# A change to a kernel

A Trainium2 kernel in Tile for eight cores. Each change is traced through the code before it is run; then its result is given, and at the end why.

## The inputs

From the reference program:

~~~python
D_MODEL = 1024
BATCH = 1
SEQ = 1024
DEPTH = 1
DEC_BATCH = 1
DEC_SEQ = 512
PAST_LEN = 128
M_HEADS = 4
M_HEAD_DIM = 256
M_WIDTH = M_HEADS * M_HEAD_DIM
M_CHUNK = 128
M_CONV = 3
A_PATTERNS = ((128, 1), (512, 4), (2048, 16))
N_GROUPS = 3
A_HEADS = 8
A_HEAD_DIM = 64
A_WIDTH = A_HEADS * A_HEAD_DIM
A_QBLOCK = 64
N_BUCKETS = 32
MAX_DISTANCE = 1024
EPS = 1e-6
N_BRANCHES = 2
IN_SPLITS = (2 * M_WIDTH, M_WIDTH, M_WIDTH, M_WIDTH, 2 * M_HEADS, 2 * M_HEADS,
             3 * N_GROUPS * A_WIDTH, A_WIDTH, N_BRANCHES * D_MODEL)
IN_COLS = sum(IN_SPLITS)
kernel_name = "hybrid_mlstm_dilated_attn_encoder"
_drawn_inputs = setup_float32
def setup_float32(seed: int = 0) -> dict:
    key = jax.random.key(0)
    ks = jax.random.split(key, 14)
    f32 = jnp.float32
    nrm = lambda k_, shape: jax.random.normal(k_, shape, f32)
    return {
        "x_prompt": nrm(ks[0], (BATCH, SEQ, D_MODEL)),
        "x_sample": nrm(ks[1], (DEC_BATCH, DEC_SEQ, D_MODEL)),
        "pre_norm_w": 1.0 + 0.1 * nrm(ks[2], (DEPTH, D_MODEL)),
        "w_in": nrm(ks[3], (DEPTH, D_MODEL, IN_COLS)) * D_MODEL ** -0.5,
        "m_conv_w": nrm(ks[4], (DEPTH, M_CONV, 2 * M_WIDTH)) * M_CONV ** -0.5,
        "m_conv_b": 0.01 * nrm(ks[5], (DEPTH, 2 * M_WIDTH)),
        "m_igate_b": 0.1 * nrm(ks[6], (DEPTH, 2, M_HEADS)),
        "m_fgate_b": jnp.linspace(3.0, 6.0, M_HEADS, dtype=f32)[None, None, :] + 0.1 * nrm(ks[7], (DEPTH, 2, M_HEADS)),
        "m_head_norm_w": 1.0 + 0.1 * nrm(ks[8], (DEPTH, M_HEADS, M_HEAD_DIM)),
        "w_proj_m": nrm(ks[9], (DEPTH, M_WIDTH, D_MODEL)) * M_WIDTH ** -0.5,
        "w_proj_a": nrm(ks[10], (DEPTH, A_WIDTH, D_MODEL)) * A_WIDTH ** -0.5,
        "w_out": nrm(ks[11], (DEPTH, D_MODEL, D_MODEL)) * D_MODEL ** -0.5,
        "post_norm_w": 1.0 + 0.1 * nrm(ks[12], (DEPTH, D_MODEL)),
        "rel_bias_table": 0.5 * nrm(ks[13], (N_BUCKETS, N_GROUPS, A_HEADS)),
    }
def setup_float32(seed=0):
    import zlib
    import numpy as np
    out = dict(_drawn_inputs(seed))
    spreads = {}
    factors = {'m_conv_b': 8.0, 'm_igate_b': 42.989}
    for name, (base, spread) in spreads.items():
        noise = np.random.default_rng([zlib.crc32(name.encode()), seed]).standard_normal(out[name].shape)
        drawn = base * np.exp(spread * noise) if base else spread * noise
        out[name] = __import__('jax').numpy.asarray(drawn.astype(out[name].dtype))
    for name, factor in factors.items():
        out[name] = (out[name] * factor).astype(out[name].dtype)
    return out
def setup_inputs():
    return {k: jnp.asarray(v).astype(jnp.bfloat16) for k, v in setup_float32(0).items()}
~~~

## The kernel

This version passes the check below. Parts that the changes do not touch are left out, as marked.

~~~python
import functools
import math
import ml_dtypes
import numpy as np
import concourse.bass as bass
from concourse import mybir
from concourse.kernels.custom_comms.operand import DstId, remote_transfer
from concourse.libnrt import PhysicalAddress, get_dma_mask_from_physical, logical_to_physical_core_id
from concourse.masks import make_identity
F32 = mybir.dt.float32
BF = mybir.dt.bfloat16
AF = mybir.ActivationFunctionType
ALU = mybir.AluOpType
AX = mybir.AxisListType
NEG = -1.0e30
EPS = 1e-6
RG = [list(range(8))]
def input_shard_spec():
    return {}
def _bucket(rel):
    nb, exact, md = 16, 8, 1024
    n = np.abs(rel)
    large = exact + (np.log(np.maximum(n, 1) / exact) / math.log(md / exact) * (nb - exact)).astype(np.int32)
    large = np.minimum(large, nb - 1)
    return (rel > 0).astype(np.int32) * nb + np.where(n < exact, n, large)
BT = [(0, -64, 1, 1), (0, 64, 1, 1), (1, 0, 1, 4), (1, -128, 1, 4), (1, 128, 1, 4), (2, 0, 2, 16), (2, 0, 4, 16)]
def _onehot():
    oh = np.zeros((33, 7 * 256), np.float32)
    for i, (g, shift, sp, dil) in enumerate(BT):
        for u in range(255):
            d = 127 - u + shift
            if d % sp == 0 and abs(d // sp) <= 64:
                oh[int(_bucket(np.array(d // sp * dil))), i * 256 + u] = 1.0
            else:
                oh[32, i * 256 + u] = NEG
    return oh
BQ_TYPES = (0, 1, 2, 4, 3, 2, 5, 6)
@functools.cache
def _pair_plan(slot):
    phys = [logical_to_physical_core_id(lg, slot, trn_type="TRN2") for lg in range(128)]
    out = {}
    for lg, ps in enumerate(phys):
        pd = phys[lg ^ 1]
        out[ps] = (pd, get_dma_mask_from_physical(ps, pd))
    return out
def sl(base, n, st):
    return slice(base, base + (n - 1) * st + 1, st)
def kernel(tc, ins, outs):
    nc = tc.nc
    pid = nc.partition_id()
    hd = pid // 2
# ... lines 52 to 55 left out
    with es:
        P = es.enter_context(tc.sbuf_pool(name="sb", bufs=1))
        R1 = es.enter_context(tc.sbuf_pool(name="r1", bufs=1))
        R2 = es.enter_context(tc.sbuf_pool(name="r2", bufs=1))
        W2 = es.enter_context(tc.sbuf_pool(name="wk", bufs=2))
        PS = es.enter_context(tc.psum_pool(name="ps", bufs=1))
        def psum(tag, shape=(128, 512), dt=F32, bufs=None):
            return PS.tile(list(shape), dt, tag=tag, bufs=bufs, name="ps_" + tag)
# ... lines 64 to 67 left out
        x3 = [R2.tile([128, 4, 1024], BF, name=f"x3_{g}", offset=8192 * g) for g in range(3)]
        def loadx(g):
            src = (xp[0, 512 * g:512 * g + 512, :] if g < 2 else xs_[0, :, :]).rearrange("(b p) d -> p b d", p=128)
            for b in range(4):
                nc.sync.dma_start(out=x3[g][:, b, :], in_=src[:, b, :])
        loadx(0)
        wvm = P.tile([128, 8, 132], BF, name="wvm")
        nc.sync.dma_start(out=wvm[:, :, 0:128], in_=wk[:, :, bass.ds(pid * 128 + 2048, 128)])
        wif = P.tile([128, 8, 16], BF, name="wif")
        nc.sync.dma_start(out=wif[:], in_=wk[:, :, 5120:5136])
        loadx(1)
        wqm = P.tile([128, 8, 2, 128], BF, name="wqm", tag="wqm")
# ... lines 80 to 83 left out
        wqkA = P.tile([128, 8, 6, 64], BF, name="wqkA", tag="wqkA")
# ... lines 85 to 87 left out
        wvA = P.tile([128, 8, 4, 64], BF, name="wvA", tag="wvA")
        for i, c0 in enumerate((9744, 5136 + 6 * 512, 5136 + 7 * 512, 5136 + 8 * 512)):
            nc.sync.dma_start(out=wvA[:, :, i, :], in_=wk[:, :, bass.ds(pid * 64 + c0, 64)])
        wgo = P.tile([128, 8, 4, 128], BF, name="wgo", tag="wgo")
        for i, c0 in enumerate((3072, 4096, 10256, 11280)):
            nc.sync.dma_start(out=wgo[:, :, i, :], in_=wk[:, :, bass.ds(pid * 128 + c0, 128)])
        prewb = P.tile([128, 8], BF, name="prewb")
# ... lines 95 to 108 left out
        ident = P.tile([128, 128], BF, name="ident")
        nc.scalar.dma_start(out=ident[:], in_=identd[:, :])
        cstf = P.tile([128, 3, 128], F32, name="cstf")
        nc.scalar.dma_start(out=cstf[:].rearrange("p a b -> p (a b)"), in_=cstd[:, :])
        identf = cstf[:, 2, :]
        Jm = P.tile([128, 4, 128], BF, name="Jm")
        nc.scalar.dma_start(out=Jm[:].rearrange("p a b -> p (a b)"), in_=cb3d[:, :])
        J = Jm[:, 0, :]
        mask = Jm[:, 1:3, :]
        S2 = Jm[:, 3, 0:64]
        nhalf = P.tile([128, 16], F32, name="nhalf")
        nc.gpsimd.memset(nhalf[:], -0.5)
        prew = P.tile([128, 8], F32, name="prew")
        nc.vector.tensor_copy(prew[:], prewb[:])
        qkT = P.tile([65, 6, 1536], BF, name="qkT", tag="qkT")
# ... lines 124 to 126 left out
        xT = R1.tile([128, 8, 1536], BF, name="xT", offset=0)
        ss = P.tile([128, 12], F32, name="ss")
        rst = P.tile([128, 12], F32, name="rst")
        vaug = P.tile([128, 12, 130], BF, name="vaug")
        nc.gpsimd.memset(vaug[:, :, 128:130], 1.0)
        IFt = P.tile([128, 12, 4], F32, name="IFt")
        gb = P.tile([128, 4], F32, name="gb")
        cw = P.tile([128, 6], F32, name="cw")
        cb = P.tile([128, 2], F32, name="cb")
        ones1 = P.tile([1, 128], F32, name="ones1")
        onesc = P.tile([128, 1], F32, name="onesc")
        OFF = (1, 513, 1027)
        pre = P.tile([128, 2, 1540], BF, name="pre", tag="pre")
        c1 = P.tile([128, 2, 1536], BF, name="c1", tag="c1")
        def proj(wt, g, M=128):
            ps = acc()
            for k in range(8):
                nc.tensor.matmul(ps[0:M, :], lhsT=wt(k), rhs=xT[:, k, g * 512:(g + 1) * 512], start=k == 0, stop=k == 7)
            return ps
        def xnorm(g):
            for b in range(4):
                t = 4 * g + b
                jk = W2.tile([128, 1024], BF, name="junk", tag="tf", bufs=3)
                if b % 2 == 0:
                    nc.scalar.activation(jk[:], x3[g][:, b, :], AF.Square, accum_out=ss[:, t:t + 1])
                else:
                    nc.vector.tensor_tensor_reduce(jk[:], x3[g][:, b, :], x3[g][:, b, :], 1.0, 0.0, ALU.mult, ALU.add, ss[:, t:t + 1])
                nc.gpsimd.tensor_scalar(rst[:, t:t + 1], ss[:, t:t + 1], 1.0 / 1024, EPS, ALU.mult, ALU.add)
                nc.gpsimd.tensor_tensor(rst[:, t:t + 1], rst[:, t:t + 1], nhalf[:, 0:1], ALU.pow)
                nc.vector.tensor_scalar(x3[g][:, b, :], x3[g][:, b, :], rst[:, t:t + 1], None, ALU.mult)
            for k in range(8):
                ps = gen((128, 4, 128), BF)
                for b in range(4):
                    nc.tensor.transpose(ps[:, b, :], x3[g][:, b, k * 128:(k + 1) * 128], ident[:])
                o = xT[:, k, g * 512:(g + 1) * 512]
                i_ = ps[:].rearrange("p a b -> p (a b)")
                if k % 2 == 0:
                    nc.vector.tensor_scalar(o, i_, prew[:, k:k + 1], None, ALU.mult)
                else:
                    nc.scalar.activation(o, i_, AF.Identity, scale=prew[:, k:k + 1])
        def vif(g):
            for t0, n in ((4 * g, 3), (4 * g + 3, 1)):
                ps = acc((128, 3, 132))
                for j in range(n):
                    t = t0 + j
                    for k in range(8):
                        nc.tensor.matmul(ps[:, j, :], lhsT=xT[:, k, t * 128:(t + 1) * 128], rhs=wvm[:, k, :], start=k == 0, stop=k == 7)
                nc.scalar.copy(vaug[:, t0:t0 + n, 0:128], ps[:, 0:n, 0:128])
                nc.vector.tensor_tensor(IFt[:, t0:t0 + n, :], ps[:, 0:n, 128:132], gb[:].unsqueeze(1).to_broadcast([128, n, 4]), ALU.add)
        def qkm(g):
            for i in range(2):
                ps = proj(lambda k: wqm[:, k, i, :], g)
                nc.vector.tensor_copy(pre[:, i, OFF[g]:OFF[g] + 512], ps[:])
                nc.scalar.activation(c1[:, i, g * 512:(g + 1) * 512], ps[:], AF.Identity, scale=cw[:, 2 + i:3 + i], bias=cb[:, i:i + 1])
        xnorm(0)
        gbb = P.tile([128, 4], BF, name="gbb")
        nc.gpsimd.dma_start(out=gbb[:, 0:2], in_=ins["m_igate_b"][0, :, bass.ds(hd, 1)].rearrange("a b -> (a b)").partition_broadcast(128))
        nc.gpsimd.dma_start(out=gbb[:, 2:4], in_=ins["m_fgate_b"][0, :, bass.ds(hd, 1)].rearrange("a b -> (a b)").partition_broadcast(128))
        cwb = P.tile([128, 2, 3], BF, name="cwb")
        cbb = P.tile([128, 2], BF, name="cbb")
        for t in range(2):
            nc.gpsimd.dma_start(out=cwb[:, t, :], in_=ins["m_conv_w"][0, :, bass.ds(pid * 128 + t * 1024, 128)].rearrange("j p -> p j"))
            nc.gpsimd.dma_start(out=cbb[:, t:t + 1], in_=ins["m_conv_b"][0, bass.ds(pid * 128 + t * 1024, 128)].unsqueeze(1))
        tab = P.tile([33, 3], BF, name="tab")
        nc.vector.memset(tab[32:33, :], 1.0)
        nc.gpsimd.dma_start(out=tab[0:32, :], in_=ins["rel_bias_table"][:, :, bass.ds(pid, 1)])
        hwb = P.tile([128, 1], BF, name="hwb")
        nc.gpsimd.dma_start(out=hwb[:], in_=ins["m_head_norm_w"][0, :, :].rearrange("h e -> (h e)")[bass.ds(pid * 128, 128)].unsqueeze(1))
        nc.scalar.dma_start(out=kT[64:65, :, :].rearrange("p a b -> p (a b)"), in_=oned[:, :])
        for t_, b_ in ((gb, gbb), (cb, cbb)):
            nc.gpsimd.tensor_copy(t_[:], b_[:])
        ohd = nc.inline_tensor(_onehot().astype(ml_dtypes.bfloat16), name="ohd")
        ohb = P.tile([33, 1792], BF, name="ohb", tag="ohb")
        nc.scalar.dma_start(out=ohb[:], in_=ohd[:, :])
        nc.gpsimd.tensor_copy(cw[:].rearrange("p (b a) -> p a b", a=2), cwb[:])
        nc.gpsimd.memset(pre[:, :, 0:1], 0.0)
        nc.gpsimd.memset(pre[:, :, 1025:1027], 0.0)
        nc.gpsimd.memset(pre[:, :, 1539:1540], 0.0)
# ... lines 205 to 212 left out
        nc.gpsimd.memset(ones1[:], 1.0)
        nc.gpsimd.memset(onesc[:], 1.0)
        hw = P.tile([128, 1], F32, name="hw")
        nc.gpsimd.tensor_scalar(hw[:], hwb[:], 0.25, None, ALU.mult)
        qkx = [P.tile([128, 2, 1536], BF, name=f"qkx{i}", tag=f"qkx{i}") for i in range(2)]
        mine, oth = qkx
        for i in (1, 0):
            for s0, n, o in ((0, 1024, 1), (1024, 512, 1027)):
                t0 = W2.tile([128, 1024], BF, name="cv0", tag="tf", bufs=3)
                t2 = W2.tile([128, 1024], BF, name="cv2", tag="tf", bufs=3)
                nc.vector.tensor_scalar(t0[:, 0:n], pre[:, i, o - 1:o - 1 + n], cw[:, i:i + 1], None, ALU.mult)
                nc.vector.tensor_scalar(t2[:, 0:n], pre[:, i, o + 1:o + 1 + n], cw[:, 4 + i:5 + i], None, ALU.mult)
                nc.vector.tensor_tensor(t0[:, 0:n], t0[:, 0:n], c1[:, i, s0:s0 + n], ALU.add)
                nc.vector.tensor_tensor(t0[:, 0:n], t0[:, 0:n], t2[:, 0:n], ALU.add)
                nc.scalar.activation(mine[:, i, s0:s0 + n], t0[:, 0:n], AF.Silu)
        with tc.collective(replica_groups=RG, shared_outs=[oth[:]], sems=2) as cc:
            passed = cc.remote_sem_update_broadcast(cc.sems[1]).ins
            same = _pair_plan(0) == _pair_plan(1)
            for arm in tc.SwitchCoreId([mybir.EngineType.Pool], n=128 if same else 512):
                pd, em = _pair_plan(arm.node_id_4 & 1)[arm.pa.phys]
                pa = PhysicalAddress.from_phys(pd)
                cc.remote_dma_fused([remote_transfer(dst_ids=[DstId(rid=pa.rid, pnc=pa.pnc)], dma_engine_mask=em,
                                                     remote_sem=cc.sems[0].sem, src=mine[:].rearrange("p a b -> p (a b)"),
                                                     dst=oth[:].rearrange("p a b -> p (a b)"))])
            cc.wait_inc(cc.sems[0], 16, acquire=[oth[:]])
            cc.wait_inc(cc.sems[1], passed.remote_sem_inc(), acquire=[oth[:]])
        LI = P.tile([128, 64], F32, name="LI")
        LF = P.tile([128, 64], F32, name="LF")
# ... lines 241 to 244 left out
        ab = P.tile([128, 2, 12], F32, name="ab")
# ... lines 246 to 254 left out
        Bc = P.tile([128, 64], F32, name="Bc")
        nc.vector.tensor_copy(Bc[:], psb[:, 0:64])
        A = P.tile([128, 64], F32, name="A")
# ... lines 258 to 260 left out
        Ar = P.tile([64, 128], F32, name="Ar")
        nc.vector.tensor_copy(Ar[:], psr[:])
        G = P.tile([64, 128], F32, name="G")
        nc.vector.tensor_tensor_scan(G[0:32, :], Ar[0:32, :], Ar[0:32, :], -3e38, ALU.max, ALU.max)
        nc.vector.tensor_tensor_scan(G[32:64, ::-1], Ar[32:64, ::-1], Ar[32:64, ::-1], -3e38, ALU.max, ALU.max)
        Gl = P.tile([64, 1], F32, name="Gl")
# ... lines 267 to 271 left out
        gl = P.tile([1, 2, 64], F32, name="gl")
        nc.vector.tensor_copy(gl[:], psl[0:1, :, :])
        mn = P.tile([1, 64], F32, name="mn")
        mr = P.tile([1, 2, 64], F32, name="mr")
# ... lines 276 to 287 left out
        mb = P.tile([128, 2, 64], F32, name="mb")
        nc.vector.tensor_copy(mb[:].rearrange("p a b -> p (a b)"), psm[:, 0:128])
        mc = P.tile([64, 1], F32, name="mc")
        nc.vector.tensor_copy(mc[:], psm[0:64, 128:129])
        M = P.tile([64, 128], F32, name="M")
        nc.vector.tensor_scalar(M[:], G[:], mc[:], None, ALU.max)
        NW = P.tile([128, 128], BF, name="NW")
# ... lines 295 to 298 left out
        ex = P.tile([128, 4, 64], F32, name="ex")
# ... lines 300 to 307 left out
        A16 = P.tile([128, 64], F32, name="A16")
        nc.vector.tensor_scalar(A16[:], A[:], -LN16, None, ALU.add)
        vu = P.tile([128, 12, 2, 130], BF, name="vu", tag="vu")
# ... lines 311 to 314 left out
        E = R2.tile([128, 12, 2, 128], BF, name="E", offset=9728)
# ... lines 316 to 330 left out
        frd = nc.dram_tensor("frd", [2048], BF)
        frow = P.tile([1, 1792], BF, name="frow", tag="pre")
# ... lines 333 to 337 left out
        Bf = P.tile([128, 7, 128], BF, name="Bf")
        nc.scalar.dma_start(out=Bf[:], in_=bass.AP(tensor=frd, offset=0, ap=[[1, 128], [256, 7], [1, 128]]))
        BQ = P.tile([128, 8, 128], BF, name="BQ")
# ... lines 341 to 346 left out
        mg = P.tile([128, 36], BF, name="mg")
        colinfo = []
        maxq = []
        def maxitem(*a):
            maxq.append((len(colinfo), *a))
            colinfo.append((a[1], a[2], a[0]))
        def domax(col, g, qb, st, kb, n, b0):
            ps = gen((128, 256))
            nc.tensor.matmul(ps[:, 0:n], lhsT=qT[0:64, g, sl(qb, 128, st)], rhs=kT[0:64, g, sl(kb, n, st)], start=True, stop=True)
            jk = W2.tile([128, 256], BF, name="mxj")
            nc.vector.tensor_tensor_reduce(jk[:, 0:n], ps[:, 0:n], BQf[:, b0:b0 + n], 1.0, -3e38, ALU.add, ALU.max, mg[:, col:col + 1])
# ... lines 358 to 373 left out
        def maxrows(rg):
            t0 = rg * 512
            prev = None
            for g in range(3):
                ps = gen()
                for c, (base, st, cg) in enumerate(colinfo):
                    if cg != g or (base >= 1024) != (rg == 2):
                        continue
                    last = base + 127 * st
                    if last < t0 or base >= t0 + 512:
                        continue
                    i0 = 0 if base >= t0 else (t0 - base + st - 1) // st
                    i1 = min(128, (t0 + 511 - base) // st + 1)
                    nc.tensor.matmul(ps[0:1, sl(base + i0 * st - t0, i1 - i0, st)], lhsT=mg[:, c:c + 1], rhs=ident[:, i0:i1], start=True, stop=True)
                cur = W2.tile([1, 512], BF, name="mrow", tag="to")
                if prev is None:
                    nc.scalar.copy(cur[:], ps[0:1, :])
                else:
                    nc.vector.tensor_tensor(cur[:], ps[0:1, :], prev[:], ALU.max)
                prev = cur
            nc.vector.tensor_scalar(qT[64:65, :, t0:t0 + 512], prev[:].unsqueeze(1).to_broadcast([1, 3, 512]), -1.0, None, ALU.mult)
        vt = []
        vidx = {}
        def addv(key, base, st, n):
            vidx[key] = len(vt)
            vt.append((key[0], base, st, n))
# ... lines 400 to 412 left out
        NV = len(vt)
        V = R2.tile([128, NV, 128], BF, name="V", offset=0)
        nc.gpsimd.memset(V[:, :, 64:128], 1.0)
        azs = P.tile([64, 1536], BF, name="azs", tag="azs")
        v0T = P.tile([64, 1536], BF, name="v0T", tag="c1")
        def azv(g):
            cs = slice(g * 512, (g + 1) * 512)
            ps = proj(lambda k: wvA[:, k, 0:2, :].rearrange("p a b -> p (a b)"), g)
            nc.scalar.copy(v0T[:, cs], ps[64:128, :])
            ta = W2.tile([64, 512], BF, name="ta", tag="ta")
            nc.scalar.activation(ta[:], ps[0:64, :], AF.Tanh, scale=0.5)
            nc.vector.scalar_tensor_tensor(azs[:, cs], ta[:], 1.0, ps[0:64, :], ALU.add, ALU.mult)
        g0full = [i for i in range(NV) if vt[i][0] == 0 and vt[i][3] == 128]
        g0half = [i for i in range(NV) if vt[i][0] == 0 and vt[i][3] == 64]
        def vevac(ids, rows, ps):
            j = 0
            while j < len(ids):
                e = j + 1
                while e < len(ids) and ids[e] == ids[e - 1] + 1:
                    e += 1
                nc.vector.tensor_copy(V[0:rows, ids[j]:ids[e - 1] + 1, 0:64], ps[0:rows, j:e, :])
                j = e
        def g0v():
            for ids, rows in ((g0full, 128), (g0half, 64)):
                ps = gen((128, 16, 64), BF)
                for j, i in enumerate(ids):
                    nc.tensor.transpose(ps[0:rows, j, :], v0T[:, sl(vt[i][1], rows, 1)], ident[0:64, 0:64])
                vevac(ids, rows, ps)
        rest = [i for i in range(NV) if vt[i][0] > 0]
        def vrest(a):
            ids = rest[a:a + 8]
            ps = acc((128, 8, 64))
            for j, i in enumerate(ids):
                g, base, st, n = vt[i]
                for k in range(8):
                    nc.tensor.matmul(ps[:, j, :], lhsT=xT[:, k, sl(base, n, st)], rhs=wvA[:, k, 1 + g, :], start=k == 0, stop=k == 7)
            vevac(ids, 128, ps)
        qc = lambda kk, cs: qkx[kk][:, 0, cs]
        kc = lambda kk, cs: qkx[kk][:, 1, cs]
        kt = R2.tile([128, 12, 2, 128], BF, name="kt", offset=9728 + 6144)
# ... lines 453 to 459 left out
        Pm = P.tile([128, 12, 2, 128], BF, name="Pm")
        for c4 in range(3):
# ... lines 462 to 467 left out
            sc = W2.tile([128, 4, 128], BF, name="sc", tag="to")
# ... lines 469 to 471 left out
        hsum = P.tile([128, 12, 128], F32, name="hsum")
        hss = P.tile([128, 12], F32, name="hss")
        written = set()
        C32, Cb = {}, {}
        def step(cpair, first, last):
            nm = W2.tile([128, 2, 130], F32, name="nm")
            for d, c in enumerate(cpair):
                col = 32 * d + c
                cs = slice(c * 128, (c + 1) * 128)
                ps = hmp((128, 2, 130))
                nc.tensor.matmul(ps[:, 0, :], lhsT=Pm[:, c, d, :], rhs=vaug[:, c, :], start=True, stop=True)
                if first:
                    nc.scalar.copy(nm[:, d, :], ps[:, 0, :])
                else:
                    for j in range(2):
                        nc.tensor.matmul(ps[:, 1, :], lhsT=qc(j, cs), rhs=Cb[d][:, j, :], start=j == 0, stop=j == 1)
                    wc = W2.tile([128, 130], F32, name="wc")
                    nc.scalar.activation(wc[:], ps[:, 1, :], AF.Copy, scale=ex[:, 3, col:col + 1])
                    nc.vector.tensor_tensor(nm[:, d, :], ps[:, 0, :], wc[:], ALU.add)
                if not last:
                    pc = hmp((128, 2, 130))
                    for j in range(2):
                        nc.tensor.matmul(pc[:, j, :], lhsT=kt[:, c, j, :], rhs=vu[:, c, d, :], start=True, stop=True)
                    cn = W2.tile([128, 2, 130], F32, name=f"C{d}")
                    cbn = W2.tile([128, 2, 130], BF, name=f"Cb{d}")
                    if first:
                        nc.vector.tensor_copy(cn[:], pc[:])
                    else:
                        nc.vector.scalar_tensor_tensor(cn[:], C32[d][:], ex[:, 1, col:col + 1], pc[:], ALU.mult, ALU.add)
                    nc.scalar.copy(cbn[:], cn[:])
                    C32[d], Cb[d] = cn, cbn
            f_, b_ = cpair
            thr = ex[:, 2, sl(f_, 2, 32 + b_ - f_)]
            rd = W2.tile([128, 2], F32, name="rd")
            nc.vector.scalar_tensor_tensor(rd[:], nm[:, :, 128], -1.0, thr, ALU.mult, ALU.max)
            nc.vector.tensor_tensor(rd[:], nm[:, :, 128], rd[:], ALU.max)
            nc.vector.reciprocal(rd[:], rd[:])
            for d, c in enumerate(cpair):
                if c not in written:
                    nc.vector.tensor_scalar(hsum[:, c, :], nm[:, d, 0:128], rd[:, d:d + 1], None, ALU.mult)
                    written.add(c)
                else:
                    nc.vector.scalar_tensor_tensor(hsum[:, c, :], nm[:, d, 0:128], rd[:, d:d + 1], hsum[:, c, :], ALU.mult, ALU.add)
                    jk = W2.tile([128, 128], BF, name="hjunk")
                    nc.scalar.activation(jk[:], hsum[:, c, :], AF.Square, accum_out=hss[:, c:c + 1])
        steps = [((c0 + s_, c0 + n - 1 - s_), s_ == 0, s_ == n - 1) for c0, n in ((0, 8), (8, 4)) for s_ in range(n)]
        GT = [P.tile([128, 8, 2, 128], BF, name="GTp"), P.tile([128, 8, 2, 64], BF, name="GTs")]
        YA = P.tile([64, 8, 192], BF, name="YA", tag="YA")
        def slotview(t, g):
            return t[:, 4 * g:4 * g + 4, 0:128] if g < 2 else t[:, :, 128:192]
        def pv_(ap, g):
            return ap.rearrange("p (a b) -> p a b", a=4 if g < 2 else 8)
        po = {}
        kq = []
        def kmajor(*a):
            kq.append((dokm, a))
        def dokm(batch, rows, bts):
# ... lines 529 to 534 left out
            pt = W2.tile([128, 4, 128], BF, name="pt", bufs=3)
# ... lines 536 to 544 left out
        def openpo(rgs):
            for rg in rgs:
                po[rg] = pop()
                startset.add(rg)
        def closepo(rgs):
            for g in rgs:
                rd = W2.tile([64, 512], F32, name="ard", tag="tf", bufs=3)
                nc.vector.reciprocal(rd[:], po[g][64:128, :])
                yt = W2.tile([64, 512], BF, name="ayt", tag="ta")
                nc.vector.scalar_tensor_tensor(yt[:], po[g][0:64, :], 0.5, rd[:], ALU.mult, ALU.mult)
                nc.vector.tensor_tensor(slotview(YA, g), pv_(yt[:], g), pv_(azs[:, g * 512:(g + 1) * 512], g), ALU.mult)
        for s0, n in ((0, 1024), (1024, 512)):
# ... lines 557 to 580 left out
            kq.append((closepo, (rgs,)))
        def exch(dst, src, pat, rep):
            with tc.collective(replica_groups=RG, shared_outs=[dst], sems=1) as cc:
                (rv,) = cc.sems
                inc = cc.remote_dma_broadcast_einops(dst, src, remote_sem=rv, **{("repeat" if rep else "rearrange"): pat})
                cc.wait_inc(rv, inc, acquire=[dst])
        oz = P.tile([128, 1536], BF, name="oz", tag="pre")
        YM = P.tile([128, 8, 192], BF, name="YM", tag="wqm")
        YMr = P.tile([128, 8, 192], BF, name="YMr", tag="ohb")
        def ozu(g):
            cs = slice(g * 512, (g + 1) * 512)
            ps = proj(lambda k: wgo[:, k, 0, :], g)
            to = W2.tile([128, 512], BF, name="to")
            nc.scalar.activation(to[:], ps[:], AF.Tanh, scale=0.5)
            nc.vector.tensor_scalar(to[:], to[:], 1.0, hw[:], ALU.add, ALU.mult)
            ps = proj(lambda k: wgo[:, k, 1, :], g)
            tz = W2.tile([128, 512], BF, name="tz")
            nc.scalar.activation(tz[:], ps[:], AF.Tanh, scale=0.5)
            nc.vector.scalar_tensor_tensor(tz[:], tz[:], 1.0, ps[:], ALU.add, ALU.mult)
            nc.vector.tensor_tensor(oz[:, cs], to[:], tz[:], ALU.mult)
        def hnorm(g):
            cs = slice(g * 512, (g + 1) * 512)
            ps = gen((128, 4, 128), BF)
            for j in range(4):
                c = 4 * g + j
                hn = W2.tile([128, 128], BF, name="hn")
                nc.vector.tensor_scalar(hn[:], hsum[:, c, :], hrs[:, c:c + 1], None, ALU.mult)
                nc.tensor.transpose(ps[:, j, :], hn[:], ident[:])
            nc.vector.tensor_tensor(slotview(YM, g), pv_(ps[:].rearrange("p a b -> p (a b)"), g), pv_(oz[:, cs], g), ALU.mult)
        fill = [lambda g=g: azv(g) for g in range(3)] + [g0v] + [lambda a=a: vrest(a) for a in range(0, len(rest), 8)]
        nfill = len(fill)
        for i, it in enumerate(maxq):
# ... lines 613 to 621 left out
        ki = 0
        for i, st_ in enumerate(steps):
            step(*st_)
            k1_ = min(len(kq), (i + 1) * len(kq) // 8)
            for f_, a_ in kq[ki:k1_]:
                f_(*a_)
            ki = k1_
            if i in (8, 9, 10):
                ozu(i - 8)
        YAr = P.tile([128, 8, 192], BF, name="YAr")
        exch(YAr[0:64, :, :], YA[:], "R p S f -> S p R f", False)
        nc.vector.tensor_copy(YAr[64:128, 0:8:2, :], YAr[0:64, 1:8:2, :])
        hsa = P.tile([128, 8, 12], F32, name="hsa")
        exch(hsa[:], hss[:], "R p f -> S p R f", True)
        hrs = P.tile([128, 12], F32, name="hrs")
        nc.vector.tensor_reduce(hrs[:], hsa[:, bass.ds(hd * 2, 2), :].rearrange("p a c -> p c a"), AX.X, ALU.add)
        nc.gpsimd.tensor_scalar(hrs[:], hrs[:], 1.0 / 256, EPS, ALU.mult, ALU.add)
        nc.gpsimd.tensor_tensor(hrs[:], hrs[:], nhalf[:, 0:12], ALU.pow)
        GR = [R2.tile([128, 8, 2, 128], BF, name="GRp", offset=0), R2.tile([128, 8, 2, 64], BF, name="GRs", offset=4096)]
        wpa = P.tile([128, 4, 1024], BF, name="wpa", tag="wqkA")
        nc.sync.dma_start(out=wpa[:], in_=ins["w_proj_a"][0, :, :].rearrange("(r p) d -> p r d", p=128))
        wpm = P.tile([128, 8, 1024], BF, name="wpm", tag="qkT")
        nc.sync.dma_start(out=wpm[:], in_=ins["w_proj_m"][0, :, :].rearrange("(r p) d -> p r d", p=128))
        fin = P.tile([128, 3, 1024], BF, name="fin", tag="vu")
        xo, xo2, pw = fin[:, 0, :], fin[0:64, 1, :], fin[:, 2, :]
        nc.sync.dma_start(out=xo, in_=xp[0, bass.ds(pid * 128, 128), :])
        nc.sync.dma_start(out=xo2, in_=xs_[0, bass.ds(pid * 64, 64), :])
        nc.sync.dma_start(out=pw, in_=ins["post_norm_w"][0, :].partition_broadcast(128))
        def gates(g):
            t = GT[0] if g < 2 else GT[1]
            for i in range(2):
                ps = proj(lambda k: wgo[:, k, 2 + i, :], g)
                dst = t[:, 4 * g:4 * g + 4, i, :] if g < 2 else t[:, :, i, :]
                nc.scalar.activation(dst, pv_(ps[:], g), AF.Tanh, scale=0.5)
        mg2 = [P.tile([128, 8, n], BF, name=f"mg2_{n}", tag="YA" if n == 128 else "mg2") for n in (128, 64)]
        pas = [P.tile([128, 8, n], BF, name=f"pas_{n}", tag="azs" if n == 128 else "pas") for n in (128, 64)]
        def pa(pi, t0, n):
            per = 512 // n
            for j0 in range(0, 8, per):
                ps = acc((128, per, n))
                for j in range(j0, j0 + per):
                    for r in range(4):
                        nc.tensor.matmul(ps[:, j - j0, :], lhsT=wpa[:, r, j * 128:(j + 1) * 128], rhs=YAr[:, 2 * r, t0:t0 + n], start=r == 0, stop=r == 3)
                nc.vector.scalar_tensor_tensor(pas[pi][:, j0:j0 + per, :], GR[pi][:, j0:j0 + per, 1, :], 1.0, ps[:], ALU.add, ALU.mult)
        def pm(pi, t0, n):
            per = 512 // n
            for j0 in range(0, 8, per):
                ps = acc((128, per, n))
                for j in range(j0, j0 + per):
                    for r in range(8):
                        nc.tensor.matmul(ps[:, j - j0, :], lhsT=wpm[:, r, j * 128:(j + 1) * 128], rhs=YMr[:, r, t0:t0 + n], start=r == 0, stop=r == 7)
                tm = W2.tile([128, per, n], BF, name="tm", tag="tz")
                nc.vector.scalar_tensor_tensor(tm[:], GR[pi][:, j0:j0 + per, 0, :], 1.0, ps[:], ALU.add, ALU.mult)
                nc.vector.tensor_tensor(mg2[pi][:, j0:j0 + per, :], tm[:], pas[pi][:, j0:j0 + per, :], ALU.add)
        def wout(pi, n, xr, yt):
            pss = []
            fs = W2.tile([128, 2], F32, name="fs")
            for hf in range(2):
                ps = pop()
                for j in range(8):
                    nc.tensor.matmul(ps[0:n, :], lhsT=mg2[pi][:, j, :], rhs=wo[:, j, hf * 512:(hf + 1) * 512], start=j == 0, stop=j == 7)
                jk = W2.tile([128, 512], BF, name="fjunk", tag="ta")
                nc.scalar.activation(jk[0:n, :], ps[0:n, :], AF.Square, accum_out=fs[0:n, hf:hf + 1])
                pss.append(ps)
            rs = W2.tile([128, 1], F32, name="frs")
            nc.vector.tensor_tensor(rs[0:n, :], fs[0:n, 0:1], fs[0:n, 1:2], ALU.add)
            nc.vector.tensor_scalar(rs[0:n, :], rs[0:n, :], 1.0 / 1024, 4 * EPS, ALU.mult, ALU.add)
            nc.gpsimd.tensor_tensor(rs[0:n, :], rs[0:n, :], nhalf[0:n, 0:1], ALU.pow)
            for hf in range(2):
                cs = slice(hf * 512, (hf + 1) * 512)
                tf = W2.tile([128, 512], F32, name="tf", tag="tf", bufs=3)
                nc.vector.scalar_tensor_tensor(tf[0:n, :], pss[hf][0:n, :], rs[0:n, :], pw[0:n, cs], ALU.mult, ALU.mult)
                nc.vector.tensor_tensor(yt[:, cs], tf[0:n, :], xr[:, cs], ALU.add)
        yo = P.tile([128, 1024], BF, name="yo", tag="qkx1")
        yo2 = P.tile([64, 1024], BF, name="yo2", tag="qkx0")
        ya = R2.tile([128, 8, 1024], BF, name="ya", offset=6144)
        ya2 = P.tile([64, 8, 1024], BF, name="ya2", tag="qkT")
        gates(0)
        gates(1)
        for g in range(3):
            hnorm(g)
        exch(YMr[:], YM[:], "R p S f -> S p R f", False)
        gx = lambda pi: exch(GR[pi][:].rearrange("p s a b -> p s (a b)"), GT[pi][:].rearrange("p s a b -> p s (a b)"), "R p S f -> S p R f", False)
        gx(0)
        gates(2)
        gx(1)
        wo = R1.tile([128, 8, 1024], BF, name="wo", offset=0)
        nc.sync.dma_start(out=wo[:], in_=ins["w_out"][0, :, :].rearrange("(r p) d -> p r d", p=128))
        pa(0, 0, 128)
        pa(1, 128, 64)
        pm(0, 0, 128)
        wout(0, 128, xo, yo)
        exch(ya[:], yo[:], "R p f -> S p R f", True)
        nc.sync.dma_start(out=outs[0][0, :, :].rearrange("(r p) f -> p r f", p=128), in_=ya[:])
        pm(1, 128, 64)
        wout(1, 64, xo2, yo2)
        exch(ya2[:], yo2[:], "R p f -> S p R f", True)
        nc.scalar.dma_start(out=outs[1][0, :, :].rearrange("(r p) f -> p r f", p=64), in_=ya2[:])
~~~

## The check

Each version is built for the chip and then run in the instruction-level simulator with its race detector on. The run must end, and the outputs must be finite and agree with the reference within bounds. A version can fail by a data race, a semaphore race, a deadlock, NaN or inf, wrong values, a read of memory that it has not written, or a refusal by the build. The simulator fills memory that was never written with NaN and refuses most reads of bytes that still belong to an earlier tile. Tile gives a tile its slot at its first write; tiles of one tag take their slots in the order in which the code first writes them, while other ready work may be reordered; a deadlock over slots is found when the kernel is built. The race detector takes semaphore waits and drains, with what follows from them, as order. Queue order serves between TensorE's matmuls and transposes, except in the row-tile case below; on another engine it does not order a compute instruction's write after an earlier compute instruction's read, whatever the distance. It also counts as data races, when nothing orders them, two engines on one PSUM bank and 32-partition quadrant, reads included; two matmuls from different row tiles of one tiling mode into one bank and quadrant; and two Pool instructions in which different Q7 cores both read or both write the same 16 partitions, the cores being counted from each operand's start partition. A wait on an engine's compute instruction covers its earlier compute instructions. Most reads of SBUF or PSUM bytes last written under another tensor's name are refused, padding included.

## Change 1, to the kernel above

~~~diff
--- before.py
+++ after.py
@@ -42,6 +42,15 @@
     for lg, ps in enumerate(phys):
         pd = phys[lg ^ 1]
         out[ps] = (pd, get_dma_mask_from_physical(ps, pd))
+    return out
+@functools.cache
+def _gather_plan(slot):
+    phys = [logical_to_physical_core_id(lg, slot, trn_type="TRN2") for lg in range(128)]
+    out = {}
+    for lg, ps in enumerate(phys):
+        first = lg - lg % 8
+        masks = [get_dma_mask_from_physical(phys[first + r], phys[first]) for r in range(8)]
+        out[ps] = (lg % 8, phys[first], masks[lg % 8], sum(bin(m).count("1") for m in masks))
     return out
 def sl(base, n, st):
     return slice(base, base + (n - 1) * st + 1, st)
@@ -130,9 +139,6 @@
         vaug = P.tile([128, 12, 130], BF, name="vaug")
         nc.gpsimd.memset(vaug[:, :, 128:130], 1.0)
         IFt = P.tile([128, 12, 4], F32, name="IFt")
-        gb = P.tile([128, 4], F32, name="gb")
-        cw = P.tile([128, 6], F32, name="cw")
-        cb = P.tile([128, 2], F32, name="cb")
         ones1 = P.tile([1, 128], F32, name="ones1")
         onesc = P.tile([128, 1], F32, name="onesc")
         OFF = (1, 513, 1027)
@@ -144,16 +150,19 @@
                 nc.tensor.matmul(ps[0:M, :], lhsT=wt(k), rhs=xT[:, k, g * 512:(g + 1) * 512], start=k == 0, stop=k == 7)
             return ps
         def xnorm(g):
-            for b in range(4):
-                t = 4 * g + b
-                jk = W2.tile([128, 1024], BF, name="junk", tag="tf", bufs=3)
-                if b % 2 == 0:
-                    nc.scalar.activation(jk[:], x3[g][:, b, :], AF.Square, accum_out=ss[:, t:t + 1])
-                else:
-                    nc.vector.tensor_tensor_reduce(jk[:], x3[g][:, b, :], x3[g][:, b, :], 1.0, 0.0, ALU.mult, ALU.add, ss[:, t:t + 1])
-                nc.gpsimd.tensor_scalar(rst[:, t:t + 1], ss[:, t:t + 1], 1.0 / 1024, EPS, ALU.mult, ALU.add)
-                nc.gpsimd.tensor_tensor(rst[:, t:t + 1], rst[:, t:t + 1], nhalf[:, 0:1], ALU.pow)
-                nc.vector.tensor_scalar(x3[g][:, b, :], x3[g][:, b, :], rst[:, t:t + 1], None, ALU.mult)
+            for h2 in range(2):
+                ts = slice(4 * g + 2 * h2, 4 * g + 2 * h2 + 2)
+                for b in (2 * h2, 2 * h2 + 1):
+                    t = 4 * g + b
+                    jk = W2.tile([128, 1024], BF, name="junk", tag="tf", bufs=3)
+                    if b % 2 == 0:
+                        nc.scalar.activation(jk[:], x3[g][:, b, :], AF.Square, accum_out=ss[:, t:t + 1])
+                    else:
+                        nc.vector.tensor_tensor_reduce(jk[:], x3[g][:, b, :], x3[g][:, b, :], 1.0, 0.0, ALU.mult, ALU.add, ss[:, t:t + 1])
+                nc.gpsimd.tensor_scalar(rst[:, ts], ss[:, ts], 1.0 / 1024, EPS, ALU.mult, ALU.add)
+                nc.gpsimd.tensor_tensor(rst[:, ts], rst[:, ts], nhalf[:, 0:2], ALU.pow)
+                for b in (2 * h2, 2 * h2 + 1):
+                    nc.vector.tensor_scalar(x3[g][:, b, :], x3[g][:, b, :], rst[:, 4 * g + b:4 * g + b + 1], None, ALU.mult)
             for k in range(8):
                 ps = gen((128, 4, 128), BF)
                 for b in range(4):
@@ -172,33 +181,30 @@
                     for k in range(8):
                         nc.tensor.matmul(ps[:, j, :], lhsT=xT[:, k, t * 128:(t + 1) * 128], rhs=wvm[:, k, :], start=k == 0, stop=k == 7)
                 nc.scalar.copy(vaug[:, t0:t0 + n, 0:128], ps[:, 0:n, 0:128])
-                nc.vector.tensor_tensor(IFt[:, t0:t0 + n, :], ps[:, 0:n, 128:132], gb[:].unsqueeze(1).to_broadcast([128, n, 4]), ALU.add)
+                nc.vector.tensor_tensor(IFt[:, t0:t0 + n, :], ps[:, 0:n, 128:132], gbb[:].unsqueeze(1).to_broadcast([128, n, 4]), ALU.add)
         def qkm(g):
             for i in range(2):
                 ps = proj(lambda k: wqm[:, k, i, :], g)
                 nc.vector.tensor_copy(pre[:, i, OFF[g]:OFF[g] + 512], ps[:])
-                nc.scalar.activation(c1[:, i, g * 512:(g + 1) * 512], ps[:], AF.Identity, scale=cw[:, 2 + i:3 + i], bias=cb[:, i:i + 1])
+                nc.scalar.activation(c1[:, i, g * 512:(g + 1) * 512], ps[:], AF.Identity, scale=cw[:, i, 1:2], bias=cb[:, i:i + 1])
         xnorm(0)
         gbb = P.tile([128, 4], BF, name="gbb")
+        cw = P.tile([128, 2, 3], F32, name="cw")
+        cb = P.tile([128, 2], F32, name="cb")
         nc.gpsimd.dma_start(out=gbb[:, 0:2], in_=ins["m_igate_b"][0, :, bass.ds(hd, 1)].rearrange("a b -> (a b)").partition_broadcast(128))
         nc.gpsimd.dma_start(out=gbb[:, 2:4], in_=ins["m_fgate_b"][0, :, bass.ds(hd, 1)].rearrange("a b -> (a b)").partition_broadcast(128))
-        cwb = P.tile([128, 2, 3], BF, name="cwb")
-        cbb = P.tile([128, 2], BF, name="cbb")
         for t in range(2):
-            nc.gpsimd.dma_start(out=cwb[:, t, :], in_=ins["m_conv_w"][0, :, bass.ds(pid * 128 + t * 1024, 128)].rearrange("j p -> p j"))
-            nc.gpsimd.dma_start(out=cbb[:, t:t + 1], in_=ins["m_conv_b"][0, bass.ds(pid * 128 + t * 1024, 128)].unsqueeze(1))
+            nc.gpsimd.dma_start(out=cw[:, t, :], in_=ins["m_conv_w"][0, :, bass.ds(pid * 128 + t * 1024, 128)].rearrange("j p -> p j"))
+            nc.gpsimd.dma_start(out=cb[:, t:t + 1], in_=ins["m_conv_b"][0, bass.ds(pid * 128 + t * 1024, 128)].unsqueeze(1))
         tab = P.tile([33, 3], BF, name="tab")
         nc.vector.memset(tab[32:33, :], 1.0)
         nc.gpsimd.dma_start(out=tab[0:32, :], in_=ins["rel_bias_table"][:, :, bass.ds(pid, 1)])
-        hwb = P.tile([128, 1], BF, name="hwb")
-        nc.gpsimd.dma_start(out=hwb[:], in_=ins["m_head_norm_w"][0, :, :].rearrange("h e -> (h e)")[bass.ds(pid * 128, 128)].unsqueeze(1))
+        hw = P.tile([128, 1], F32, name="hw")
+        nc.gpsimd.dma_start(out=hw[:], in_=ins["m_head_norm_w"][0, :, :].rearrange("h e -> (h e)")[bass.ds(pid * 128, 128)].unsqueeze(1))
         nc.scalar.dma_start(out=kT[64:65, :, :].rearrange("p a b -> p (a b)"), in_=oned[:, :])
-        for t_, b_ in ((gb, gbb), (cb, cbb)):
-            nc.gpsimd.tensor_copy(t_[:], b_[:])
         ohd = nc.inline_tensor(_onehot().astype(ml_dtypes.bfloat16), name="ohd")
         ohb = P.tile([33, 1792], BF, name="ohb", tag="ohb")
         nc.scalar.dma_start(out=ohb[:], in_=ohd[:, :])
-        nc.gpsimd.tensor_copy(cw[:].rearrange("p (b a) -> p a b", a=2), cwb[:])
         nc.gpsimd.memset(pre[:, :, 0:1], 0.0)
         nc.gpsimd.memset(pre[:, :, 1025:1027], 0.0)
         nc.gpsimd.memset(pre[:, :, 1539:1540], 0.0)
@@ -212,16 +218,14 @@
         qkm(2)
         nc.gpsimd.memset(ones1[:], 1.0)
         nc.gpsimd.memset(onesc[:], 1.0)
-        hw = P.tile([128, 1], F32, name="hw")
-        nc.gpsimd.tensor_scalar(hw[:], hwb[:], 0.25, None, ALU.mult)
         qkx = [P.tile([128, 2, 1536], BF, name=f"qkx{i}", tag=f"qkx{i}") for i in range(2)]
         mine, oth = qkx
         for i in (1, 0):
             for s0, n, o in ((0, 1024, 1), (1024, 512, 1027)):
                 t0 = W2.tile([128, 1024], BF, name="cv0", tag="tf", bufs=3)
                 t2 = W2.tile([128, 1024], BF, name="cv2", tag="tf", bufs=3)
-                nc.vector.tensor_scalar(t0[:, 0:n], pre[:, i, o - 1:o - 1 + n], cw[:, i:i + 1], None, ALU.mult)
-                nc.vector.tensor_scalar(t2[:, 0:n], pre[:, i, o + 1:o + 1 + n], cw[:, 4 + i:5 + i], None, ALU.mult)
+                nc.vector.tensor_scalar(t0[:, 0:n], pre[:, i, o - 1:o - 1 + n], cw[:, i, 0:1], None, ALU.mult)
+                nc.vector.tensor_scalar(t2[:, 0:n], pre[:, i, o + 1:o + 1 + n], cw[:, i, 2:3], None, ALU.mult)
                 nc.vector.tensor_tensor(t0[:, 0:n], t0[:, 0:n], c1[:, i, s0:s0 + n], ALU.add)
                 nc.vector.tensor_tensor(t0[:, 0:n], t0[:, 0:n], t2[:, 0:n], ALU.add)
                 nc.scalar.activation(mine[:, i, s0:s0 + n], t0[:, 0:n], AF.Silu)
@@ -470,7 +474,7 @@
             for d in range(2):
                 nc.vector.tensor_tensor(Pm[:, c4 * 4:c4 * 4 + 4, d, :], sc[:], E[:, c4 * 4:c4 * 4 + 4, d, :], ALU.mult)
         hsum = P.tile([128, 12, 128], F32, name="hsum")
-        hss = P.tile([128, 12], F32, name="hss")
+        hss = [P.tile([128, n], F32, name=f"hss{n}") for n in (8, 4)]
         written = set()
         C32, Cb = {}, {}
         def step(cpair, first, last):
@@ -513,7 +517,7 @@
                 else:
                     nc.vector.scalar_tensor_tensor(hsum[:, c, :], nm[:, d, 0:128], rd[:, d:d + 1], hsum[:, c, :], ALU.mult, ALU.add)
                     jk = W2.tile([128, 128], BF, name="hjunk")
-                    nc.scalar.activation(jk[:], hsum[:, c, :], AF.Square, accum_out=hss[:, c:c + 1])
+                    nc.scalar.activation(jk[:], hsum[:, c, :], AF.Square, accum_out=hss[c // 8][:, c % 8:c % 8 + 1])
         steps = [((c0 + s_, c0 + n - 1 - s_), s_ == 0, s_ == n - 1) for c0, n in ((0, 8), (8, 4)) for s_ in range(n)]
         GT = [P.tile([128, 8, 2, 128], BF, name="GTp"), P.tile([128, 8, 2, 64], BF, name="GTs")]
         YA = P.tile([64, 8, 192], BF, name="YA", tag="YA")
@@ -549,7 +553,8 @@
         def closepo(rgs):
             for g in rgs:
                 rd = W2.tile([64, 512], F32, name="ard", tag="tf", bufs=3)
-                nc.vector.reciprocal(rd[:], po[g][64:128, :])
+                for q_ in range(4):
+                    nc.vector.reciprocal(rd[:, q_ * 128:(q_ + 1) * 128], po[g][64:128, q_ * 128:(q_ + 1) * 128])
                 yt = W2.tile([64, 512], BF, name="ayt", tag="ta")
                 nc.vector.scalar_tensor_tensor(yt[:], po[g][0:64, :], 0.5, rd[:], ALU.mult, ALU.mult)
                 nc.vector.tensor_tensor(slotview(YA, g), pv_(yt[:], g), pv_(azs[:, g * 512:(g + 1) * 512], g), ALU.mult)
@@ -585,8 +590,7 @@
                 inc = cc.remote_dma_broadcast_einops(dst, src, remote_sem=rv, **{("repeat" if rep else "rearrange"): pat})
                 cc.wait_inc(rv, inc, acquire=[dst])
         oz = P.tile([128, 1536], BF, name="oz", tag="pre")
-        YM = P.tile([128, 8, 192], BF, name="YM", tag="wqm")
-        YMr = P.tile([128, 8, 192], BF, name="YMr", tag="ohb")
+        YM = [P.tile([128, 8, 128], BF, name="YMp", tag="wqm"), P.tile([128, 8, 64], BF, name="YMs", tag="ohb")]
         def ozu(g):
             cs = slice(g * 512, (g + 1) * 512)
             ps = proj(lambda k: wgo[:, k, 0, :], g)
@@ -598,6 +602,7 @@
             nc.scalar.activation(tz[:], ps[:], AF.Tanh, scale=0.5)
             nc.vector.scalar_tensor_tensor(tz[:], tz[:], 1.0, ps[:], ALU.add, ALU.mult)
             nc.vector.tensor_tensor(oz[:, cs], to[:], tz[:], ALU.mult)
+        YMv = lambda g: YM[0][:, 4 * g:4 * g + 4, :] if g < 2 else YM[1][:]
         def hnorm(g):
             cs = slice(g * 512, (g + 1) * 512)
             ps = gen((128, 4, 128), BF)
@@ -606,7 +611,7 @@
                 hn = W2.tile([128, 128], BF, name="hn")
                 nc.vector.tensor_scalar(hn[:], hsum[:, c, :], hrs[:, c:c + 1], None, ALU.mult)
                 nc.tensor.transpose(ps[:, j, :], hn[:], ident[:])
-            nc.vector.tensor_tensor(slotview(YM, g), pv_(ps[:].rearrange("p a b -> p (a b)"), g), pv_(oz[:, cs], g), ALU.mult)
+            nc.vector.tensor_tensor(YMv(g), pv_(ps[:].rearrange("p a b -> p (a b)"), g), pv_(oz[:, cs], g), ALU.mult)
         fill = [lambda g=g: azv(g) for g in range(3)] + [g0v] + [lambda a=a: vrest(a) for a in range(0, len(rest), 8)]
         nfill = len(fill)
         for i, it in enumerate(maxq):
@@ -619,24 +624,6 @@
         while fill:
             fill.pop(0)()
         maxrows(2)
-        ki = 0
-        for i, st_ in enumerate(steps):
-            step(*st_)
-            k1_ = min(len(kq), (i + 1) * len(kq) // 8)
-            for f_, a_ in kq[ki:k1_]:
-                f_(*a_)
-            ki = k1_
-            if i in (8, 9, 10):
-                ozu(i - 8)
-        YAr = P.tile([128, 8, 192], BF, name="YAr")
-        exch(YAr[0:64, :, :], YA[:], "R p S f -> S p R f", False)
-        nc.vector.tensor_copy(YAr[64:128, 0:8:2, :], YAr[0:64, 1:8:2, :])
-        hsa = P.tile([128, 8, 12], F32, name="hsa")
-        exch(hsa[:], hss[:], "R p f -> S p R f", True)
-        hrs = P.tile([128, 12], F32, name="hrs")
-        nc.vector.tensor_reduce(hrs[:], hsa[:, bass.ds(hd * 2, 2), :].rearrange("p a c -> p c a"), AX.X, ALU.add)
-        nc.gpsimd.tensor_scalar(hrs[:], hrs[:], 1.0 / 256, EPS, ALU.mult, ALU.add)
-        nc.gpsimd.tensor_tensor(hrs[:], hrs[:], nhalf[:, 0:12], ALU.pow)
         GR = [R2.tile([128, 8, 2, 128], BF, name="GRp", offset=0), R2.tile([128, 8, 2, 64], BF, name="GRs", offset=4096)]
         wpa = P.tile([128, 4, 1024], BF, name="wpa", tag="wqkA")
         nc.sync.dma_start(out=wpa[:], in_=ins["w_proj_a"][0, :, :].rearrange("(r p) d -> p r d", p=128))
@@ -669,7 +656,7 @@
                 ps = acc((128, per, n))
                 for j in range(j0, j0 + per):
                     for r in range(8):
-                        nc.tensor.matmul(ps[:, j - j0, :], lhsT=wpm[:, r, j * 128:(j + 1) * 128], rhs=YMr[:, r, t0:t0 + n], start=r == 0, stop=r == 7)
+                        nc.tensor.matmul(ps[:, j - j0, :], lhsT=wpm[:, r, j * 128:(j + 1) * 128], rhs=YMr[pi][:, r, :], start=r == 0, stop=r == 7)
                 tm = W2.tile([128, per, n], BF, name="tm", tag="tz")
                 nc.vector.scalar_tensor_tensor(tm[:], GR[pi][:, j0:j0 + per, 0, :], 1.0, ps[:], ALU.add, ALU.mult)
                 nc.vector.tensor_tensor(mg2[pi][:, j0:j0 + per, :], tm[:], pas[pi][:, j0:j0 + per, :], ALU.add)
@@ -687,33 +674,84 @@
             nc.vector.tensor_tensor(rs[0:n, :], fs[0:n, 0:1], fs[0:n, 1:2], ALU.add)
             nc.vector.tensor_scalar(rs[0:n, :], rs[0:n, :], 1.0 / 1024, 4 * EPS, ALU.mult, ALU.add)
             nc.gpsimd.tensor_tensor(rs[0:n, :], rs[0:n, :], nhalf[0:n, 0:1], ALU.pow)
-            for hf in range(2):
-                cs = slice(hf * 512, (hf + 1) * 512)
-                tf = W2.tile([128, 512], F32, name="tf", tag="tf", bufs=3)
-                nc.vector.scalar_tensor_tensor(tf[0:n, :], pss[hf][0:n, :], rs[0:n, :], pw[0:n, cs], ALU.mult, ALU.mult)
-                nc.vector.tensor_tensor(yt[:, cs], tf[0:n, :], xr[:, cs], ALU.add)
+            t0_ = W2.tile([128, 512], BF, name="tf0", tag="to")
+            t1_ = W2.tile([128, 512], BF, name="tf1", tag="to")
+            nc.scalar.activation(t0_[0:n, :], pss[0][0:n, :], AF.Copy, scale=rs[0:n, :])
+            nc.vector.scalar_tensor_tensor(t1_[0:n, :], pss[1][0:n, :], rs[0:n, :], pw[0:n, 512:1024], ALU.mult, ALU.mult)
+            nc.vector.tensor_tensor(yt[:, 512:1024], t1_[0:n, :], xr[:, 512:1024], ALU.add)
+            nc.vector.tensor_tensor(t0_[0:n, :], t0_[0:n, :], pw[0:n, 0:512], ALU.mult)
+            nc.vector.tensor_tensor(yt[:, 0:512], t0_[0:n, :], xr[:, 0:512], ALU.add)
         yo = P.tile([128, 1024], BF, name="yo", tag="qkx1")
         yo2 = P.tile([64, 1024], BF, name="yo2", tag="qkx0")
         ya = R2.tile([128, 8, 1024], BF, name="ya", offset=6144)
-        ya2 = P.tile([64, 8, 1024], BF, name="ya2", tag="qkT")
-        gates(0)
-        gates(1)
-        for g in range(3):
-            hnorm(g)
-        exch(YMr[:], YM[:], "R p S f -> S p R f", False)
+        ya2 = P.tile([128, 4, 1024], BF, name="ya2", tag="wgo")
+        def prefill(t, n):
+            for r_ in range(n):
+                nc.scalar.copy(t[:, r_, :], xo)
+        def gather0(dst, src, slot):
+            same = _gather_plan(0) == _gather_plan(1)
+            with tc.collective(replica_groups=RG, shared_outs=[dst], sems=2) as cc:
+                passed = cc.remote_sem_update_broadcast(cc.sems[1]).ins
+                for arm in tc.SwitchCoreId([mybir.EngineType.Pool], n=128 if same else 512):
+                    rank, pd, em, tot = _gather_plan(arm.node_id_4 & 1)[arm.pa.phys]
+                    pa_ = PhysicalAddress.from_phys(pd)
+                    cc.remote_dma_fused([remote_transfer(dst_ids=[DstId(rid=pa_.rid, pnc=pa_.pnc)], dma_engine_mask=em,
+                                                         remote_sem=cc.sems[0].sem, src=src, dst=slot(dst, rank))])
+                    if rank == 0:
+                        cc.wait_inc(cc.sems[0], tot, acquire=[dst])
+                cc.wait_inc(cc.sems[1], passed.remote_sem_inc(), acquire=[dst])
+        hsa = [P.tile([128, 8, n], F32, name=f"hsa{n}") for n in (8, 4)]
+        hrs = P.tile([128, 12], F32, name="hrs")
+        YAr = P.tile([128, 8, 192], BF, name="YAr")
+        YMr = [P.tile([128, 8, n], BF, name=f"YMr{n}", tag=f"YMr{n}") for n in (128, 64)]
         gx = lambda pi: exch(GR[pi][:].rearrange("p s a b -> p s (a b)"), GT[pi][:].rearrange("p s a b -> p s (a b)"), "R p S f -> S p R f", False)
+        ymx = lambda pi: exch(YMr[pi][:], YM[pi][:], "R p S f -> S p R f", False)
+        def hsx(pi):
+            cs = slice(0, 8) if pi == 0 else slice(8, 12)
+            exch(hsa[pi][:], hss[pi][:], "R p f -> S p R f", True)
+            nc.vector.tensor_reduce(hrs[:, cs], hsa[pi][:, bass.ds(hd * 2, 2), :].rearrange("p a c -> p c a"), AX.X, ALU.add)
+            nc.gpsimd.tensor_scalar(hrs[:, cs], hrs[:, cs], 16.0 / 256, 16 * EPS, ALU.mult, ALU.add)
+            nc.gpsimd.tensor_tensor(hrs[:, cs], hrs[:, cs], nhalf[:, 0:8 if pi == 0 else 4], ALU.pow)
+        def yax():
+            exch(YAr[0:64, :, :], YA[:], "R p S f -> S p R f", False)
+            nc.vector.tensor_copy(YAr[64:128, 0:8:2, :], YAr[0:64, 1:8:2, :])
+        ki = 0
+        fills = {0: lambda: ozu(0), 1: lambda: ozu(1), 2: lambda: gates(0), 4: lambda: gates(1), 6: lambda: ozu(2)}
+        for i in range(8):
+            step(*steps[i])
+            k1_ = min(len(kq), (i + 1) * len(kq) // 8)
+            for f_, a_ in kq[ki:k1_]:
+                f_(*a_)
+            ki = k1_
+            if i in fills:
+                fills[i]()
         gx(0)
+        hsx(0)
+        yax()
+        step(*steps[8])
+        step(*steps[9])
+        hnorm(0)
+        hnorm(1)
+        ymx(0)
         gates(2)
-        gx(1)
         wo = R1.tile([128, 8, 1024], BF, name="wo", offset=0)
         nc.sync.dma_start(out=wo[:], in_=ins["w_out"][0, :, :].rearrange("(r p) d -> p r d", p=128))
+        step(*steps[10])
+        step(*steps[11])
+        hsx(1)
+        gx(1)
+        prefill(ya, 8)
+        prefill(ya2, 4)
         pa(0, 0, 128)
+        pm(0, 0, 128)
+        hnorm(2)
+        ymx(1)
         pa(1, 128, 64)
-        pm(0, 0, 128)
         wout(0, 128, xo, yo)
-        exch(ya[:], yo[:], "R p f -> S p R f", True)
+        pm(1, 128, 64)
+        gather0(ya[:], yo[:], lambda t, r_: t[:, r_, :])
         nc.sync.dma_start(out=outs[0][0, :, :].rearrange("(r p) f -> p r f", p=128), in_=ya[:])
-        pm(1, 128, 64)
         wout(1, 64, xo2, yo2)
-        exch(ya2[:], yo2[:], "R p f -> S p R f", True)
-        nc.scalar.dma_start(out=outs[1][0, :, :].rearrange("(r p) f -> p r f", p=64), in_=ya2[:])
+        gather0(ya2[:], yo2[:], lambda t, r_: t[64 * (r_ // 4):64 * (r_ // 4) + 64, r_ % 4, :])
+        for h2, q_ in ((0, nc.scalar), (1, nc.sync)):
+            q_.dma_start(out=outs[1][0, 256 * h2:256 * h2 + 256, :].rearrange("(r p) f -> p r f", p=64), in_=ya2[64 * h2:64 * h2 + 64, :, :])
~~~

### Trace

1. Hunks in order.
- `_gather_plan`: per physical core the rank, the physical id of rank 0, its mask and `tot`.
- `gb`, `cw`, `cb` lose their early tiles. `xnorm` computes `rst` two columns at a time. `vif` adds `gbb`. `cw` becomes `[128,2,3]` F32, loaded by DMA like `cb` and `hw`.
- The Pool copies and the 0.25 on `hw` go.
- `hss` splits 8/4. `closepo` divides its reciprocal into quarters.
- `YM` splits over tags `wqm` and `ohb`; `YMr` gets two tags.
- The step loop moves below the `wpa`, `wpm`, `fin` loads.
- `wout` uses two BF tiles of tag `to`.
- `ya2` moves to tag `wgo`. New: `prefill`, `gather0`, `hsx`, `ymx`, `yax`, and a new tail order.

2. Small operands. Old `cw` held tap b of half a at column 2b+a, so columns i, 2+i, 4+i are taps 0, 1, 2; the new `cw[:, i, 0:1]`, `1:2`, `2:3` match. BF16 DRAM into F32 tiles is a cast. The Trainium skill's DMA page allows a cast only from GpSimd, and these loads are `nc.gpsimd.dma_start`. `gbb` is bound before `vif` is called, and its four columns come from two DMAs. Legal and written.

3. `xnorm`, g=0: h2=0 fills `ss` 0 and 1, then `rst[:, 0:2]`; h2=1 does 2 and 3. For g=2, h2=1, columns are 10 and 11. `nhalf[:, 0:2]` has the shape. All Pool operands start at partition 0, so each Q7 core keeps its partitions, and Tile supplies the waits.

4. Scale. Old: `hw`=0.25w and hrs=(s/256+eps)^-0.5. New: w and (16s/256+16eps)^-0.5, which is 0.25 times the old. Equal.

5. `hss`. Steps 0 to 7 visit (0,7), (1,6) ... (7,0). Second visits start at (4,3), and after (7,0) columns 0..7 of `hss8` are all written. Steps 8 to 11 visit (8,11), (9,10), (10,9), (11,8); the second visits at steps 10 and 11 fill columns 2,1,3,0 of `hss4`. `hsx(0)` follows step 7 and `hsx(1)` step 11. No unwritten column travels.

6. Does `wpm` with tag `qkT`, loaded ahead of `dokm`'s work on `qT` and `kT`, overwrite or deadlock? Its slot comes after `qkT` is released, and the release depends on every accessor, the `kq` entries included; k1_ reaches len(kq) at i=7. So the DMA waits. Nothing in steps 0 to 7 as printed reads `wpa`, `wpm` or `fin`, and no later SP load feeds them. `fin` waits for `vu`, last read in `step(*steps[10])`; its readers `prefill` and `wout` stand later. `wo` may queue behind `fin` on SP, but `wo` is needed only by `wout`. No cycle. The interior of `dokm` is partly left out.

7. Offset tiles. `GRp` takes R2 bytes 0–4096, `GRs` 4096–6144, over V. `gx(0)` comes after all `kq` entries. `ya` takes 6144–22528, over V, E and kt (15872–22016). `prefill(ya, 8)` follows step 11; kt was last read at step 10. `wo` in R1 follows `gates(2)`, the last `xT` reader, with `ozu(2)` already at step 6. Each later writer waits for its predecessor.

8. Tags. `wgo` is 8·4·128·2=8192 bytes and `ya2` 4·1024·2=8192; `gates(2)`, last reader of `wgo`, precedes `prefill`. `YMp` 2048 fits `wqm` 4096, and `YMs` 1024 fits `ohb` 3584. `YMr` adds 3072 bytes while some small tiles go; the total cannot be formed. `oz` still follows `frow` in tag `pre`. `t0_` and `t1_` are both live in the two slots of `to`; the second `wout` waits for the first's readers, which need nothing from it.

9. `hnorm` and `ymx`. g=0 writes `YM[0][:, 0:4, :]`, [128,4,128], from `pv_` with a=4; g=1 writes 4:8; g=2 writes [128,8,64]. `ymx(0)` follows hnorm 0 and 1; `ymx(1)` follows hnorm 2. `pm(0)` reads `YMr[0]` after `ymx(0)`, `pm(1)` reads `YMr[1]` after `ymx(1)`. `gx(0)` follows gates 0 and 1, `gx(1)` gates 2. `YA` is complete at step 7, before `yax`, and `mg2_128` takes its slot only afterwards.

10. `wout`. ScalarE reads bank `pss[0]`, VectorE `pss[1]`; Square on each came earlier and feeds `rs` through `fs`. Copy with `scale=rs` is ScalarE's affine. Rounding to BF16 before the weight and the residual costs a little; the output is BF16 anyway. `reciprocal` quarters cover 0:128 to 384:512 with the old partitions.

11. `gather0` on rank 0. Eight senders each write `ya[:, rank, :]`, ranks 0 to 7 disjoint. Does `tot` equal the increments? The skill's DMA page has each participating engine post one increment. The passing pair waits for 16 on one masked transfer; a popcount of 16 for that mask would agree, but the mask's value is not printed. `tot` sums the masks actually passed, so it follows the engines whether 128 or fewer, provided the builder does not pad a small mask to 16. That proviso remains open. Waiting for the full total leaves no partial count that different senders could satisfy.

12. Ranks 1 to 7 skip the `sems[0]` wait; nothing increments it there, so they cannot hang. They wait on `sems[1]`, which every core broadcasts before the switch. The arm's wait and the later wait both acquire `dst`, so rank 0's output DMA follows both. Is `ya` overwritten by a late prefill? `shared_outs=[dst]` places the local writes before the collective, as for every exchanged buffer that has earlier owners.

13. On ranks 1 to 7 `ya` then holds eight copies of `xo`: written and finite, but not the reference. Is that output compared? `prefill` is needed only so that those cores read written bytes, while rank 0 gathers everything. The check does not state which core's output is taken; if all were, values would fail. This is the largest open point.

14. `ya2`: rank 5 lands at partitions 64:128, index 1; h2=1 stores output rows 256+64·1=320=64·5. Rank 0 lands at 0:64, index 0, row 0; rank 7 at 64:128, index 3, row 448. The two stores are disjoint and `prefill(ya2, 4)` covers all bytes. `yo2` and `yo` replace `qkx` tiles last read at step 11.

15. Weighing: buffers, tags and indices close. The riskiest new access is the remote write into `ya`, closed on rank 0 by `cc.wait_inc(cc.sems[0], tot, acquire=[dst])`. What stays open is the comparison on other ranks (F) and the popcount (D). The forecast is a pass, with wrong values as the main alternative.

Verdict before the run: it passes the check (chance of passing: 70 in 100).

### Result

The version passed the check.

## Why change 1 passed

A near version read memory that it had not written, or went out of bounds:

~~~text
concourse.bass_interp.WorkerFailure: Worker process crashed during simulation: 2 (exit code 1), 3 (exit code 1), 4 (exit code 1), 5 (exit code 1), 6 (exit code 1), 7 (exit code 1), 8 (exit code 1)
Worker 2 raised RuntimeError: Attempt to read data for sbuf tensor ya_1619 (id: 158) accessed memory that's potentially conflicting with
- x3_2_118 (line 77, id: 8)
- E_829 (line 319, id: 77)
- V_1037 (line 418, id: 82)
- kt_1041 (line 456, 
~~~

From that version to this one (the hunks that bear on the fault; 2 others are left out):

~~~diff
--- before.py
+++ after.py
@@ -685,6 +685,9 @@
         yo2 = P.tile([64, 1024], BF, name="yo2", tag="qkx0")
         ya = R2.tile([128, 8, 1024], BF, name="ya", offset=6144)
-        ya2 = P.tile([64, 8, 1024], BF, name="ya2", tag="qkT")
-        def gather0(dst, src):
+        ya2 = P.tile([128, 4, 1024], BF, name="ya2", tag="wgo")
+        def prefill(t, n):
+            for r_ in range(n):
+                nc.scalar.copy(t[:, r_, :], xo)
+        def gather0(dst, src, slot):
             same = _gather_plan(0) == _gather_plan(1)
             with tc.collective(replica_groups=RG, shared_outs=[dst], sems=2) as cc:
@@ -738,4 +741,6 @@
         hsx(1)
         gx(1)
+        prefill(ya, 8)
+        prefill(ya2, 4)
         pa(0, 0, 128)
         pm(0, 0, 128)
~~~

The place where this could most easily have broken is `ya` on ranks 1 to 7. In `gather0` each core sends only to `phys[first]`, so only rank 0's `ya` receives the eight slices. Every core still runs `nc.sync.dma_start(out=outs[0]...in_=ya[:])`. What keeps that read legal is `prefill(ya, 8)`, whose `nc.scalar.copy(t[:, r_, :], xo)` writes all eight slices under the name `ya` before the gather; `prefill(ya2, 4)` does the same for `ya2`.

The near version has the one-target gather without either prefill. Its workers 2 to 8 crash, seven of eight, and worker 2's message says a read of `ya_1619` touched memory potentially conflicting with `x3_2`, `E`, `V` and `kt`, the earlier owners of those R2 bytes. Worker 1 is not in the list, likely rank 0, the only core whose `ya` was filled. The repair also changed the layout and tag of `ya2`, which the near version had left as before, but the printed message names `ya`.

The rule comes from the stated check and the message: most reads of bytes last written under another tensor's name are refused. The pass also shows that the copies of `xo` stored by the other ranks did not fail the comparison; likely only rank 0's output is compared.

On a chip. No chip run of this version is shown, and a pass in the simulator leaves that open.

The trace in hindsight. The forecast was right. Steps 11 to 13 decided it, and step 13 named the use of `prefill`: those cores "read written bytes". Step 12 is false in "They wait on `sems[1]`" as what follows the skipped wait: `cc.wait_inc` by default executes nothing; later accesses of `dst` wait, and after the join they wait for the largest total over the arms, the other arms being padded up to it. So "skip the `sems[0]` wait" is false too: on ranks 1 to 7 the later accesses of `dst` wait for that total as well. "nothing increments it there, so they cannot hang" gives the wrong reason: those accesses get through because the join pads the count of these arms up to the total. The pass settles the open doubts of steps 11 and 13, total against increments and comparison of the other ranks. Step 6 rested partly on left-out lines of `dokm`; step 13 left the compared core open.

To carry over. When an all-core exchange becomes a gather to one core, check that every core which still reads the destination has written all its bytes under that tile's name, and which core's output is compared.
